# A change to a kernel

A Trainium2 kernel in raw Bass. Each change is traced through the code before it is run; then its result is given, and at the end why.

## The inputs

From the reference program:

~~~python
D_MODEL = 1024
BATCH = 1
SEQ = 256
DEPTH = 2
HEAD_DIM = 64
RWKV_DIM = 3 * D_MODEL // 8
CONV_DIM = D_MODEL // 4
ATTN_DIM = D_MODEL - RWKV_DIM - CONV_DIM
RWKV_HEADS = RWKV_DIM // HEAD_DIM
CONV_GROUPS = CONV_DIM // HEAD_DIM
ATTN_HEADS = ATTN_DIM // HEAD_DIM
DECAY_LORA = 32
ICLR_LORA = 32
VRES_LORA = 16
GATE_LORA = 64
RWKV_IN = 3 * RWKV_DIM + DECAY_LORA + ICLR_LORA + GATE_LORA
CONV_IN = 3 * CONV_DIM
ATTN_IN = 3 * ATTN_DIM
N_IN = RWKV_IN + CONV_IN + ATTN_IN
CONV_WIDTH = 3
DILATED_PATTERNS = ((128, 1), (512, 4), (2048, 16))
ATTN_BLOCK = 128
DIL_SPAN = ATTN_BLOCK * 16
ROPE_THETA = 10000.0
D_FF = 3584
N_EXPERTS = 8
TOP_K = 2
MOE_BLOCK = 128
N_DENSE = (DEPTH + 1) // 2
N_MOE = DEPTH // 2
NORM_EPS = 1e-6
GN_EPS = 64e-5
kernel_name = 'hybrid_rwkv7_shortconv_dilatedattn_moe'
~~~

The reference program's inputs, by name, type and shape:

~~~text
x: float32 [1, 256, 1024]
mix_norm: float32 [2, 1024]
w_in: float32 [2, 1024, 3200]
tshift_mu: float32 [2, 1280]
vres_w_in: float32 [1, 1024, 16]
vres_mu: float32 [1, 16]
vres_v0: float32 [1, 384]
vres_v2: float32 [1, 16, 384]
decay_w0: float32 [2, 384]
decay_w2: float32 [2, 32, 384]
iclr_a0: float32 [2, 384]
iclr_a2: float32 [2, 32, 384]
gate_g2: float32 [2, 64, 384]
k_k: float32 [2, 384]
k_a: float32 [2, 384]
r_k: float32 [2, 6, 64]
ln_x_w: float32 [2, 384]
ln_x_b: float32 [2, 384]
conv_w: float32 [2, 3, 256]
conv_out_norm: float32 [2, 4, 64]
q_norm: float32 [2, 64]
k_norm: float32 [2, 64]
attn_out_norm: float32 [2, 6, 64]
w_o: float32 [2, 1024, 1024]
ffn_norm: float32 [2, 1024]
dense_wg: float32 [1, 1024, 3584]
dense_wu: float32 [1, 1024, 3584]
dense_wd: float32 [1, 3584, 1024]
router: float32 [1, 1024, 8]
moe_wg: float32 [1, 8, 1024, 3584]
moe_wu: float32 [1, 8, 1024, 3584]
moe_wd: float32 [1, 8, 3584, 1024]
~~~

## The kernel

This version passes the check below. Parts that the changes do not touch are left out, as marked.

~~~python
from collections import namedtuple
from contextlib import ExitStack
import numpy as np
import concourse.bass as bass
from concourse import mybir
F32 = mybir.dt.float32
F32R = mybir.dt.float32r
I32 = mybir.dt.int32
U32 = mybir.dt.uint32
U8 = mybir.dt.uint8
ALU = mybir.AluOpType
ACT = mybir.ActivationFunctionType
AX = mybir.AxisListType
P = 128
D = 1024
T = 256
L = 2
# ... lines 18 to 25 left out
NE = 8
C = 64
NC = T // C
CW = 512
NJ = F // CW
HALF = KT * CW // 2
SLOTS = 6
DEEP = 12
FIRST_OVER = 4
# ... lines 35 to 41 left out
SEL_ROWS = 12
SEL_STEP = 32
SEL_GROUPS = (3, 2)
# ... lines 45 to 51 stand in the diff
PARAM_COLS = {}
_at = 0
for _name, _n in (("mix_norm", 8), ("mu", 10), ("w0", 3), ("a0", 3), ("k_k", 3), ("k_a", 3), ("r_k", 3), ("ln_w", 3),
                  ("ln_b", 3), ("conv_w", 6), ("conv_g", 2), ("q_g", 1), ("k_g", 1), ("out_g", 3), ("ffn_norm", 8),
                  ("vres_mu", 1), ("vres_v0", 3)):
# ... lines 57 to 63 stand in the diff
    def put(name, a):
        at, n = CONST_COLS[name]
        c[:a.shape[0], at:at + n] = a
# ... lines 67 to 79 left out
    seen = np.zeros((T, T))
    for window, dil in ((128, 1), (512, 4), (2048, 16)):
        seen += (q >= k) & (q - k <= window) & ((q - k) % dil == 0)
    bias = np.where(seen > 0, np.log(np.maximum(seen, 1)), -1e30)
# ... lines 84 to 89 stand in the diff
    for t in range(6):
# ... lines 91 to 103 left out
def decoder_trunk(nc, x, consts, masks, params, lora, vres_v2, w_in, w_tail, w_o, dense_wg, dense_wu, dense_wd,
                  router, gains, moe_wg, moe_wu, moe_wd, out):
    with ExitStack() as ctx:
        def sem(name):
            return ctx.enter_context(nc.semaphore(name))
        ring = ctx.enter_context(nc.sbuf_tensor("ring", [P, SLOTS, HALF], F32))
        ARENA = 26220
        arena = ctx.enter_context(nc.sbuf_tensor("arena", [P, ARENA], F32))
        mask8 = ctx.enter_context(nc.sbuf_tensor("mask8", [P, 12 * C], U8))
        EXTRA = 3072
# ... lines 114 to 121 stand in the diff
        acts_lo = ctx.enter_context(nc.sbuf_tensor("acts_lo", [P, KT * T], F32R))
        da_hi = ctx.enter_context(nc.sbuf_tensor("da_hi", [P, 4 * T], F32R))
        da_lo = ctx.enter_context(nc.sbuf_tensor("da_lo", [P, 4 * T], F32R))
        psum = ctx.enter_context(nc.psum_tensor("bank", [P, 8, 512], F32))
        bank = [psum[:, b, :] for b in range(8)]
# ... lines 127 to 132 left out
            def take(self, n):
                a = self.at
                self.at += n
                assert self.at <= self.size, (self.at, self.size)
                return self.ap[:, a:a + n]
# ... lines 138 to 146 left out
        rms, eps, gn_eps = small[:, 300:302], small[:, 302:303], small[:, 303:304]
        conv_rms = small[:, 304:312]
        x_sums, root_of = small[:, 312:314], small[:, 314:315]
# ... lines 150 to 193 left out
        moe = Region(arena[:, phase:ARENA], ARENA - phase)
# ... lines 195 to 202 left out
        yg = hT.rearrange("p k t -> p (k t)")[:, 0:D]
        token_gate = moe.take(4 * NE).rearrange("p (b e n) -> p b e n", b=2, e=NE)
        slot_gates = moe.take(2)
# ... lines 206 to 212 stand in the diff
        ahead_of = moe.take(NE * NE).rearrange("p (e f) -> p e f", e=NE)
        in_place = moe.take(NE * NE).rearrange("p (q e) -> p q e", q=NE)
# ... lines 215 to 228 left out
        def const(name, rows=P):
            at, n = CONST_COLS[name]
            return cst[0:rows, at:at + n]
# ... lines 232 to 234 left out
        def spread(ap, n):
            return ap.rearrange("p (a m) -> p a m", a=1).to_broadcast([ap.shape[0], n, ap.shape[1]])
        def stretch(ap, n):
            return ap.rearrange("p (m a) -> p m a", a=1).to_broadcast([ap.shape[0], ap.shape[1], n])
# ... lines 239 to 266 left out
        selin = const("selin").rearrange("p (t m) -> p t m", t=6)
        selout = const("selout", SEL_GROUPS[0] * SEL_STEP).rearrange("p (t m) -> p t m", t=6)
        lmask = mask8[:, :].rearrange("p (a l m) -> p a l m", a=2, l=6)
        eye = const("eye")
# ... lines 271 to 277 left out
        lo_ready = sem("lo_ready")
# ... lines 279 to 387 left out
        flag_ready = sem("flag_ready")
        rows_out = sem("rows_out")
        gain_in = sem("gain_in")
        router_set = sem("router_set")
        ht_ready = sem("ht_ready")
        hot_ready = sem("hot_ready")
        row_squared = sem("row_squared")
        pairs_done = sem("pairs_done")
        gate_ready = sem("gate_ready")
        out_set = sem("out_set")
        ga_done = sem("ga_done")
        ga_kept = sem("ga_kept")
        ga_low = sem("ga_low")
        raw_read = sem("raw_read")
        raw_kept = sem("raw_kept")
        sl_done = sem("sl_done")
        ac_ready = sem("ac_ready")
# ... lines 405 to 408 left out
        yg_kept = sem("yg_kept")
# ... lines 410 to 438 left out
        MOE0 = 2 * DENSE0 + 4 * 3 * NJ
# ... lines 440 to 453 left out
        ORDER = [("g", 0), ("u", 0)]
# ... lines 455 to 457 left out
        stream = []
# ... lines 459 to 472 left out
        slot_of, count_of, before = [], [], []
# ... lines 474 to 483 left out
        halves = {item[:4]: n for n, item in enumerate(stream)}
        EXPERT = [(kind, j, hf) for kind, j in ORDER for hf in range(2)]
        PER_E = len(EXPERT)
        FILLS = PER_E // SLOTS
        assert PER_E % SLOTS == 0
        e_slot = [(at_slot + i) % SLOTS for i in range(PER_E)]
# ... lines 490 to 500 stand in the diff
            EXPERT_B += [(kind, _j, hf) for hf in range(2) for kind in "gu"]
# ... lines 502 to 519 stand in the diff
            return slot_tile(slot).rearrange("p (k c) -> p k c", k=KT // 2)
# ... lines 521 to 531 left out
        def _(sp):
# ... lines 533 to 540 left out
            for n, (kind, l, j, hf, _) in enumerate(stream):
# ... lines 542 to 554 left out
                if n == 3:
                    sp.dma_start(mask_in, masks).then_inc(inputs_in, 16)
                    sp.dma_start(lora_w, lora.rearrange("l p n -> p l n")).then_inc(inputs_in, 16)
                    sp.dma_start(v2w[0:16, :], vres_v2).then_inc(inputs_in, 16)
                    sp.dma_start(router_w, router.rearrange("(k p) n -> p k n", p=P)).then_inc(inputs_in, 16)
            WEIGHTS = {"g": moe_wg, "u": moe_wu, "d": moe_wd}
# ... lines 561 to 596 stand in the diff
                    load_expert(0, EXPERT[i], e_slot[i])
                with sp.Fori(0, NE - 1) as e:
                    done = e * PIECES_E + 2 * base
                    for i in range(AHEAD, PER_E + AHEAD):
                        sp.wait_ge(lo_ready, done + 2 * (i - SLOTS + 1))
                        load_expert(e + i // PER_E, EXPERT[i % PER_E], e_slot[i % PER_E])
# ... lines 603 to 609 stand in the diff
        @block.gpsimd
        def _(pool):
            pool_steps = [0]
            def then(ins):
                pool_steps[0] += 1
                ins.then_inc(pool_step, 1)
                pool.wait_ge(pool_step, pool_steps[0])
# ... lines 617 to 639 left out
            for l in range(L):
# ... lines 641 to 645 left out
                pool.tensor_tensor(by_six(gram[2]), by_six(gram[2]), spread(const("incl"), 2 * HEADS),
                                   ALU.mult).then_inc(raw_masked, 1)
# ... lines 648 to 651 left out
# ... lines 652 to 679 stand in the diff
                return pe.matmul(out_, lhsT, rhs, start=start, stop=stop)
# ... lines 681 to 852 left out
                def place(b, h, c, q):
                    return bank[b + h % 2][q * C:(q + 1) * C, (c // 2 * NRT + h // 2) * C:(c // 2 * NRT + h // 2 + 1) * C]
# ... lines 855 to 1202 left out
                    def down(j, pieces=range(4)):
                        pe.wait_ge(da_low, j + 1)
                        for q in pieces:
                            pe.wait_ge(lo_ready, DENSE0 + 4 * place_of[("d", j)] + q + 1)
                            down_piece(j, q, range(KT)).then_inc(pc_free, 1)
# ... lines 1208 to 1237 left out
            mm(bank[6][:, 8:16], ones, sel[:, 0:8], False, True)
# ... lines 1239 to 1266 stand in the diff
                b = bank[(0 if kind == "g" else 2) + j % 2]
                for q in range(4):
                    pe.wait_ge(lo_ready, seen.pieces + (MOE0 + 4 * place_of[(kind, j)] + q + 1))
                    if kind == "g" and j == 0 and q % 2 == 0:
                        pe.wait_ge(ga_low, seen.low_x + (q // 2 + 1))
                    for i in range(2):
                        k = 2 * q + i
                        ks, cs = slice(k * P, (k + 1) * P), slice(i * CW, (i + 1) * CW)
                        last_ = three(b[:, :], xg_hi[:, ks], xg_lo[:, ks], w_hi[:, q, cs], w_lo[:, q, cs],
# ... lines 1276 to 1288 left out
            def down(j, seen):
                pe.wait_ge(at_low, seen.turned_kept + (j + 1))
                for q in range(4):
                    pe.wait_ge(lo_ready, seen.pieces + (MOE0 + 4 * place_of[("d", j)] + q + 1))
                    for hf in range(2):
                        last_ = down_half(j, q, hf)
                    last_.then_inc(pc_free, 1)
                    if j == NJ - 2 and q == 2:
                        turn(NJ - 1, seen)
            def full_chunks(seen):
                for j in range(1, NJ):
                    column_chunk("g", j, seen)
                    turn(j - 1, seen)
                    column_chunk("u", j, seen)
                    down(j - 1, seen)
# ... lines 1304 to 1329 left out
            def half_chunks(seen):
                for j in range(1, NJ):
# ... lines 1332 to 1334 left out
                    pe.wait_ge(ac_ready, seen.acts + j)
                    down_rows(j - 1, 0, seen)
# ... lines 1337 to 1379 stand in the diff
                with pe.Fori(0, NE - 1) as e:
# ... lines 1381 to 1384 left out
                    column_chunk("u", 0, over_seen(e + 1))
# ... lines 1386 to 1392 stand in the diff
                over_pass()
        @block.scalar
        def _(act):
            steps = [0]
            def then(ins):
                steps[0] += 1
                ins.then_inc(act_step, 1)
                act.wait_ge(act_step, steps[0])
# ... lines 1401 to 1597 left out
            def dense_split(kind, j, pieces=range(4)):
                for q in pieces:
                    n = halves[(kind, 0, j, q // 2)]
                    if q % 2 == 0:
                        act.wait_ge(ring_in[slot_of[n]], count_of[n])
                    act.wait_ge(pc_free, DENSE0 + 4 * place_of[(kind, j)] + q + 1)
                    copy(w_hi[:, q, :], ring[:, slot_of[n], q % 2 * PIECE:(q % 2 + 1) * PIECE]).then_inc(
                        hi_ready, 1)
            def split(kind, j, seen, pieces=range(4)):
                for q in pieces:
                    c = 4 * place_of[(kind, j)] + q
                    h = c // 2
                    if q % 2 == 0:
                        act.wait_ge(ring_in[seen.slots[h]], seen.fills + seen.counts[h])
                    act.wait_ge(pc_free, seen.pieces + (MOE0 + c + 1))
                    raw = slot_tile(seen.slots[h])[:, c % 2 * PIECE:(c % 2 + 1) * PIECE]
                    copy(w_hi[:, q, :], raw).then_inc(hi_ready, 1)
            for l in range(L):
# ... lines 1616 to 1656 left out
                for kind, n in [("cm", n) for n in (4, 5, 6, 7, 12, 13, 14, 15)]:
                    keep_unit(l, kind, n)
                    if (kind, n) == ("cm", 5):
# ... lines 1660 to 1662 left out
                        act.activation(w65, w65, ACT.Exp, scale=-DECAY).then_inc(w_ready, 1)
# ... lines 1664 to 1666 left out
                    if n in (7, 12, 13, 14):
                        split_out(l, (7, 12, 13, 14).index(n))
# ... lines 1669 to 1678 stand in the diff
                    norm(1, (wo_added, 0, 2), lambda pieces: dense_split("g", 0, pieces))
# ... lines 1680 to 1683 left out
                if l == 0:
# ... lines 1685 to 1706 left out
# ... lines 1707 to 1712 stand in the diff
            def gathered(seen):
                for f in range(2):
                    act.wait_ge(ga_done, seen.turned_x + (f + 1))
                    copy(xg_hi[:, f * CW:(f + 1) * CW], bank[1 + 2 * f][:, :]).then_inc(ga_kept, 1)
            def silu(j, seen):
                act.wait_ge(pc_free, seen.pieces + (MOE0 + 4 * (place_of[("g", j)] + 1) + PIECES))
                if j >= 2:
                    act.wait_ge(ac_ready, seen.acts + (j - 1))
                act.activation(sil_b[j % 2], bank[j % 2][:, :], ACT.Silu).then_inc(sl_done, 1)
# ... lines 1722 to 1724 left out
            def full_chunks(seen):
                for j in range(1, NJ):
# ... lines 1727 to 1730 left out
                    split("d", j - 1, seen)
# ... lines 1732 to 1743 stand in the diff
            def keep_raw(j, seen):
                act.wait_ge(raw_read, seen.halves + (place_b[("u", j, 1)] + 1))
                copy(raw_b[j % 2], bank[j % 2][:, :]).then_inc(raw_kept, 1)
            def half_silu(j, seen):
                act.wait_ge(at_done, seen.turned + (j + 1))
                if j >= 2:
# ... lines 1750 to 1783 stand in the diff
                split("u", 0, over_seen(0))
                silu(0, over_seen(0))
                with act.Fori(0, NE - 1) as e:
# ... lines 1787 to 1798 stand in the diff
                over_pass()
        @block.vector
        def _(dve):
            steps = [0]
            def then(ins):
                steps[0] += 1
                ins.then_inc(dve_step, 1)
                dve.wait_ge(dve_step, steps[0])
# ... lines 1807 to 2030 left out
            def dense_split(kind, j, pieces=range(4)):
                for q in pieces:
                    n = halves[(kind, 0, j, q // 2)]
                    dve.wait_ge(hi_ready, DENSE0 + 4 * place_of[(kind, j)] + q + 1)
                    TT(w_lo[:, q, :], ring[:, slot_of[n], q % 2 * PIECE:(q % 2 + 1) * PIECE],
                       w_hi[:, q, :].bitcast(F32), ALU.subtract).then_inc(lo_ready, 1)
            def split(kind, j, seen, pieces=range(4)):
                for q in pieces:
                    c = 4 * place_of[(kind, j)] + q
                    dve.wait_ge(hi_ready, seen.pieces + (MOE0 + c + 1))
                    raw = slot_tile(seen.slots[c // 2])[:, c % 2 * PIECE:(c % 2 + 1) * PIECE]
                    TT(w_lo[:, q, :], raw, w_hi[:, q, :].bitcast(F32), ALU.subtract).then_inc(lo_ready, 1)
# ... lines 2043 to 2046 left out
            for l in range(L):
# ... lines 2048 to 2135 left out
                for i in range(NRT):
                    STT(aT[:, i, :].rearrange("p (c t) -> p c t", c=NC),
                        kk[:, i, :].rearrange("p (c t) -> p c t", c=NC), -1.0, w65[:, i, :, 0:C],
# ... lines 2139 to 2146 stand in the diff
                    else:
                        dve.wait_ge(pc_free, PIECES + WO0[l] + KT)
# ... lines 2149 to 2156 stand in the diff
                    def dense_multiply(j):
# ... lines 2158 to 2214 left out
            def normal_rows(hf):
# ... lines 2216 to 2219 left out
                last.then_inc(ht_ready, 1)
            dve.wait_ge(gain_in, 16)
# ... lines 2222 to 2232 stand in the diff
                then(TT(per(others), counts, stretch(const("token"), NE), ALU.add))
# ... lines 2234 to 2237 left out
            def order_experts():
# ... lines 2239 to 2257 stand in the diff
                TS(flag[:, :], cmax, 0.0, None, ALU.is_gt).then_inc(flag_ready, 1)
                dve.wait_ge(flag_ready, 1)
# ... lines 2260 to 2264 left out
            def work_out_gates():
# ... lines 2266 to 2270 left out
                then(TT(per(cand), per(second), stretch(g2, NE), ALU.mult))
# ... lines 2272 to 2284 stand in the diff
                    fs = slice(f * CW, (f + 1) * CW)
                    TT(xg_lo[:, fs], bank[1 + 2 * f][:, :], xg_hi[:, fs].bitcast(F32), ALU.subtract).then_inc(ga_low, 1)
            def multiply(j, seen):
                dve.wait_ge(sl_done, seen.silus + (j + 1))
                dve.wait_ge(pc_free, seen.pieces + (MOE0 + 4 * (place_of[("u", j)] + 1) + PIECES))
# ... lines 2290 to 2312 left out
            def half_multiply(j, seen):
# ... lines 2314 to 2379 stand in the diff
# ... lines 2380 to 2387 left out
        return np.concatenate([v, v], axis=1).reshape(L, P, 1)
# ... lines 2389 to 2426 left out
~~~

## The check

Each version is built for the chip and then run in the instruction-level simulator with its race detector on. The run must end, and the outputs must be finite and agree with the reference within bounds. A version can fail by a data race, a semaphore race, a deadlock, NaN or inf, wrong values, a read of memory that it has not written, or a refusal by the build. The simulator fills memory that was never written with NaN and refuses most reads of bytes that still belong to an earlier tile.

## Change 1, to the kernel above

~~~diff
--- before.py
+++ after.py
@@ -45,7 +45,7 @@
 CONST_COLS = {}
 _at = 0
 for _name, _n in (("ident", P), ("ones", P), ("pair", P), ("cos", T), ("sin", T), ("strict", C),
-                  ("incl", C), ("eye", C), ("bias", 3 * P), ("iota", P), ("tri", P), ("token", 2), ("selin", 6 * SEL_STEP), ("selout", 6 * P)):
+                  ("incl", C), ("eye", C), ("bias", 3 * P), ("iota", P), ("tri", P), ("token", 2), ("place", NE), ("selin", 6 * SEL_STEP), ("selout", 6 * P)):
     CONST_COLS[_name] = (_at, _n)
     _at += _n
 N_CONST = _at
@@ -57,7 +57,9 @@
     PARAM_COLS[_name] = (_at, _n)
     _at += _n
 N_PARAM = _at
-PAIRS = NE // 2
+SEATS = tuple({"A": P, "B": C}[kind] for kind in "BABABAAB")
+FULL = SEATS.count(P)
+assert len(SEATS) == NE and SEATS[0] == C
 Seen = namedtuple("Seen", "pieces slots counts fills turned_x low_x acts turned turned_kept silus outs pairs halves raws")
 def constant_tables():
     c = np.zeros((P, N_CONST), np.float32)
@@ -84,6 +86,12 @@
     put("bias", np.concatenate([bias[:P, :P], bias[P:, :]], axis=1))
     put("iota", np.tile(i, (P, 1)))
     put("tri", i[:, None] < i[None, :])
+    place, at = np.zeros(NE), {P: 0, C: FULL}
+    for q in range(1, NE):
+        place[q] = at[SEATS[q]]
+        at[SEATS[q]] += 1
+    place[0] = NE - 1
+    put("place", np.tile(place, (P, 1)))
     put("token", np.stack([i, i + P], axis=1))
     selin = np.zeros((P, 6, SEL_STEP))
     selout = np.zeros((SEL_GROUPS[0] * SEL_STEP, 6, P))
@@ -114,8 +122,7 @@
         spare = ctx.enter_context(nc.sbuf_tensor("spare", [P, EXTRA], F32))
         flag = ctx.enter_context(nc.sbuf_tensor("flag", [P, 1], I32))
         order_id = ctx.enter_context(nc.sbuf_tensor("order_id", [P, NE], I32))
-        to_row = ctx.enter_context(nc.sbuf_tensor("to_row", [P, 1], U32))
-        to_half = ctx.enter_context(nc.sbuf_tensor("to_half", [P, 1], U32))
+        to_row = [ctx.enter_context(nc.sbuf_tensor(f"to_row{n}", [P, 1], U32)) for n in range(2)]
         w_hi = ctx.enter_context(nc.sbuf_tensor("w_hi", [P, PIECES, PIECE], F32R))
         w_lo = ctx.enter_context(nc.sbuf_tensor("w_lo", [P, PIECES, PIECE], F32R))
         acts_hi = ctx.enter_context(nc.sbuf_tensor("acts_hi", [P, KT * T], F32R))
@@ -206,7 +213,7 @@
         rank_sums = moe.take(3 * NE)
         act_b = [xT.rearrange("p k t -> p (k t)")[:, n * CW:(n + 1) * CW] for n in range(2)]
         sil_b = [xT.rearrange("p k t -> p (k t)")[:, n * CW:(n + 1) * CW] for n in range(2, 4)]
-        hot_full, hot_half = (moe.take(2 * P).rearrange("p (b s) -> p b s", b=2) for _ in range(2))
+        hot = [moe.take(2 * P).rearrange("p (b s) -> p b s", b=2) for _ in range(2)]
         raw_b = [spare[:, n * CW:(n + 1) * CW] for n in range(2)]
         yb = moe.take(CW)
         load_key, places, places_id, room, over_room = (moe.take(NE) for _ in range(5))
@@ -490,11 +497,9 @@
         PIECES_E = 2 * PER_E
         e_count = [16 * (filled[e_slot[i]] + i // SLOTS + 1) for i in range(PER_E)]
         e_before = [user[e_slot[i]] for i in range(SLOTS)]
-        DEEP_FILLS = 2 * PER_E // DEEP
-        assert 2 * PER_E % DEEP == 0
         deep_filled = filled + [0] * (DEEP - SLOTS - 3) + [1] * 3
-        p_slot = [(e_slot[:SLOTS] + list(range(SLOTS, DEEP)))[i % DEEP] for i in range(2 * PER_E)]
-        p_count = [16 * (deep_filled[p_slot[i]] + i // DEEP + 1) for i in range(2 * PER_E)]
+        p_slot = [(e_slot[:SLOTS] + list(range(SLOTS, DEEP)))[i % DEEP] for i in range(NE * PER_E)]
+        p_count = [16 * (deep_filled[p_slot[i]] + i // DEEP + 1) for i in range(NE * PER_E)]
         place_of = {key: i for i, key in enumerate(ORDER)}
         EXPERT_B = []
         for _j in range(NJ):
@@ -502,18 +507,17 @@
             EXPERT_B += [("d", _j - 1, hf) for hf in range(2) if _j]
         EXPERT_B += [("d", NJ - 1, hf) for hf in range(2)]
         place_b = {key: i for i, key in enumerate(EXPERT_B)}
-        def full_seen(r):
-            return Seen(r * PIECES_E, p_slot[:PER_E], p_count[:PER_E], r * (16 * DEEP_FILLS), r * 3, r * 2, r * (2 * NJ), r * (2 * NJ), r * NJ,
-                        r * (2 * NJ), r * 3, r, r * PER_E, r * NJ)
-        def half_seen(r):
-            return Seen(r * PIECES_E + PIECES_E, p_slot[PER_E:], p_count[PER_E:], r * (16 * DEEP_FILLS), r * 3 + 2, r * 2 + 2,
-                        r * (2 * NJ) + NJ, r * (2 * NJ) + NJ, r * NJ + NJ, r * (2 * NJ) + NJ, r * 3 + 2, r,
-                        r * PER_E, r * NJ)
+        def seen_before(q):
+            a, b = SEATS[:q].count(P), SEATS[:q].count(C)
+            at = slice(q * PER_E, (q + 1) * PER_E)
+            return Seen(a * PIECES_E, p_slot[at], p_count[at], 0, a * 2 + b, a * 2, q * NJ, q * NJ, a * NJ, q * NJ,
+                        a * 2 + b, q, b * PER_E, b * NJ)
         def over_seen(e):
-            a = full_seen(PAIRS)
-            return Seen(e * PIECES_E + a.pieces, e_slot, e_count, e * (16 * FILLS) + a.fills, e * 2 + a.turned_x, e * 2 + a.low_x,
-                        e * NJ + a.acts, e * NJ + a.turned, e * NJ + a.turned_kept, e * NJ + a.silus, e * 2 + a.outs,
-                        e + a.pairs, a.halves, a.raws)
+            a = seen_before(NE)
+            over_fills = 16 * (p_slot.count(e_slot[0]))
+            return Seen(e * PIECES_E + a.pieces, e_slot, e_count, e * (16 * FILLS) + over_fills, e * 2 + a.turned_x,
+                        e * 2 + a.low_x, e * NJ + a.acts, e * NJ + a.turned, e * NJ + a.turned_kept, e * NJ + a.silus,
+                        e * 2 + a.outs, e + a.pairs, a.halves, a.raws)
         def slot_tile(slot):
             return ring[:, slot, :] if slot < SLOTS else deep_slots[slot - SLOTS]
         def half_cols(slot):
@@ -561,36 +565,35 @@
             def load_expert(e, half, slot):
                 kind, j, hf = half
                 fetch(slot, WEIGHTS[kind][e][j, hf]).then_inc(ring_in[slot], 16)
-            def wait_read(r, i):
-                if i < PER_E:
-                    sp.wait_ge(lo_ready, MOE0 + r * PIECES_E + 2 * (i + 1))
+            def wait_read(n):
+                q, i = n // PER_E, n % PER_E
+                seen = seen_before(q)
+                if SEATS[q] == P:
+                    sp.wait_ge(lo_ready, MOE0 + seen.pieces + 2 * (i + 1))
                 else:
-                    sp.wait_ge(raw_read, r * PER_E + i - PER_E + 1)
-            def pair_pass():
-                for r in range(PAIRS):
-                    for i, half in enumerate(EXPERT + EXPERT_B):
-                        if r == 0 and i == PER_E:
-                            sp.wait_ge(flag_ready, 1)
-                        if i % PER_E == 0:
-                            q = 2 * r + i // PER_E
-                            e = sp.value_load(order_id[0:1, q:q + 1], min_val=0, max_val=NE - 1) if q else 0
-                        if i >= DEEP:
-                            wait_read(r, i - DEEP)
-                        elif r:
-                            wait_read(r - 1, i - DEEP + 2 * PER_E)
-                        elif i < SLOTS:
-                            sp.wait_ge(*stream[e_before[i]][4])
-                            if e_slot[i] >= FIRST_OVER:
+                    sp.wait_ge(raw_read, seen.halves + i + 1)
+            def first_pass():
+                for q in range(NE):
+                    if q == 1:
+                        sp.wait_ge(flag_ready, 1)
+                    e = sp.value_load(order_id[0:1, q:q + 1], min_val=0, max_val=NE - 1) if q else 0
+                    for i, half in enumerate(EXPERT if SEATS[q] == P else EXPERT_B):
+                        n = q * PER_E + i
+                        if n >= DEEP:
+                            wait_read(n - DEEP)
+                        elif n < SLOTS:
+                            sp.wait_ge(*stream[e_before[n]][4])
+                            if e_slot[n] >= FIRST_OVER:
                                 mixers_done(L - 1)
                         else:
                             mixers_done(L - 1)
                             sp.wait_ge(y_low, KT * L)
-                        load_expert(e, half, p_slot[i])
+                        load_expert(e, half, p_slot[n])
             AHEAD = EXPERT.index(("d", 0, 0)) + 1
             def over_pass():
-                base = MOE0 // 2 + PAIRS * PER_E
+                base = MOE0 // 2 + FULL * PER_E
                 for i in range(SLOTS):
-                    wait_read(PAIRS - 1, 2 * PER_E - 1)
+                    wait_read(NE * PER_E - 1)
                     load_expert(0, EXPERT[i], e_slot[i])
                 for i in range(SLOTS, AHEAD):
                     sp.wait_ge(lo_ready, 2 * (base + i - SLOTS + 1))
@@ -603,7 +606,7 @@
                 for i in range(AHEAD, PER_E):
                     sp.wait_ge(lo_ready, 2 * (base + (NE - 1) * PER_E + i - SLOTS + 1))
                     load_expert(NE - 1, EXPERT[i], e_slot[i])
-            pair_pass()
+            first_pass()
             over_full = sp.value_load(flag[0:1, 0:1])
             with sp.If(over_full > 0):
                 over_pass()
@@ -652,28 +655,27 @@
                 convolution(l)
                 pool.wait_ge(tt_done, 10 * l + 10)
                 pool.memset(y_cross[0:C, 0:RW], 0.0).then_inc(yc_zero, 1)
-            def add_rows(seen, done):
+            def add_rows(index, seen, done):
                 pool.wait_ge(gate_ready, seen.pairs + 1)
                 pool.wait_ge(yg_kept, seen.outs + 2)
-                pool.indirect_dma_start(out, bass.IndirectOffsetOnAxis(to_row[:, :], 0), yg, None,
+                pool.indirect_dma_start(out, bass.IndirectOffsetOnAxis(index[:, :], 0), yg, None,
                                         compute_op=ALU.add).then_inc(rows_out, 16)
                 pool.wait_ge(rows_out, 16 * (done + 1))
-            def add_halves(seen, done):
+            def add_halves(index, seen, done):
                 pool.wait_ge(gate_ready, seen.pairs + 1)
                 pool.wait_ge(yg_kept, seen.outs + 1)
                 pool.indirect_dma_start(out.rearrange("t (h d) -> (t h) d", h=2),
-                                        bass.IndirectOffsetOnAxis(to_half[:, :], 0), yb, None,
+                                        bass.IndirectOffsetOnAxis(index[:, :], 0), yb, None,
                                         compute_op=ALU.add).then_inc(rows_out, 16)
                 pool.wait_ge(rows_out, 16 * (done + 1))
             pool.wait_ge(out_set, 16)
-            for r in range(PAIRS):
-                add_rows(full_seen(r), 2 * r)
-                add_halves(half_seen(r), 2 * r + 1)
+            for q in range(NE):
+                (add_rows if SEATS[q] == P else add_halves)(to_row[q % 2], seen_before(q), q)
             pool.wait_ge(flag_ready, 1)
             over_full = pool.value_load(flag[0:1, 0:1])
             with pool.If(over_full > 0):
                 for e in range(NE):
-                    add_rows(over_seen(e), NE + e)
+                    add_rows(to_row[0], over_seen(e), NE + e)
         @block.tensor
         def _(pe):
             def mm(out_, lhsT, rhs, start=True, stop=True):
@@ -1239,28 +1241,28 @@
             mm(bank[6][:, 16:24], ones, sel[:, 0:8], True, False)
             mm(bank[6][:, 16:24], ones, sel[:, 8:16], False, True).then_inc(rank_done, 1)
             keep_awake(7, 1)
-            def gather(hots, tokens_ready=False):
+            def gather(hots, rows):
                 pe.wait_ge(hot_ready, hots)
                 for f in range(2):
-                    if tokens_ready:
-                        pe.wait_ge(ht_ready, f + 1)
                     for i in range(4):
                         k = 4 * f + i
                         for b in range(2):
                             last_ = mm(bank[1 + 2 * f][:, i * P:(i + 1) * P], h_tok[:, b, k * P:(k + 1) * P],
-                                       hot_full[:, b, :], b == 0, b == 1)
+                                       rows[:, b, :], b == 0, b == 1)
                     last_.then_inc(ga_done, 1)
-            def gather_half(hots):
+            def gather_half(hots, rows, tokens_ready=False):
                 pe.wait_ge(hot_ready, hots)
                 for k in range(KT):
+                    if tokens_ready and k % 4 == 0:
+                        pe.wait_ge(ht_ready, k // 4 + 1)
                     for b in range(2):
                         last_ = mm(bank[1][:, k * C:(k + 1) * C], h_tok[:, b, k * P:(k + 1) * P],
-                                   hot_half[:, b, 0:C], b == 0, b == 1)
+                                   rows[:, b, 0:C], b == 0, b == 1)
                 last_.then_inc(ga_done, 1)
-            def slot_pairs(e, hot, at):
+            def slot_pairs(e, rows, at):
                 for b in range(2):
-                    last_ = mm(bank[7][:, at:at + 2], hot[:, b, :], token_gate[:, b, e, :], b == 0, b == 1)
-                return last_
+                    last_ = mm(bank[7][:, at:at + 2], rows[:, b, :], token_gate[:, b, e, :], b == 0, b == 1)
+                last_.then_inc(pairs_done, 1)
             def column_chunk(kind, j, seen):
                 if j >= 2:
                     pe.wait_ge(ac_ready, seen.acts + (j - 1))
@@ -1337,43 +1339,38 @@
                     if j == NJ - 1:
                         turn_half(j, seen)
                     down_rows(j - 1, 1, seen)
-            def pair(r, first_one=False, last_one=False):
-                full, half_ = full_seen(r), half_seen(r)
-                full_chunks(full)
-                gather_half(r * 2 + 3)
-                if not first_one:
-                    pe.wait_ge(gate_ready, full.pairs)
-                slot_pairs(r * 2, hot_full, 0)
-                slot_pairs(r * 2 + 1, hot_half, 2).then_inc(pairs_done, 1)
-                down(NJ - 1, full)
-                pe.wait_ge(ga_kept, half_.turned_x + 1)
-                for hf in range(2):
-                    half_columns(0, hf, half_)
-                pe.wait_ge(yg_kept, full.outs + 2)
-                half_chunks(half_)
-                if not last_one:
-                    gather(r * 2 + 4)
-                pe.wait_ge(ac_ready, half_.acts + NJ)
-                for hf in range(2):
-                    down_rows(NJ - 1, hf, half_)
-                if not last_one:
-                    column_chunk("g", 0, full_seen(r + 1))
-                    column_chunk("u", 0, full_seen(r + 1))
-                    pe.wait_ge(yg_kept, half_.outs + 1)
-            def pair_pass():
-                gather(1, True)
-                column_chunk("g", 0, full_seen(0))
-                column_chunk("u", 0, full_seen(0))
-                pair(0, first_one=True)
-                with pe.Fori(1, PAIRS - 1) as r:
-                    pair(r)
-                pair(PAIRS - 1, last_one=True)
+            def expert(q):
+                seen, after = seen_before(q), seen_before(q + 1)
+                (full_chunks if SEATS[q] == P else half_chunks)(seen)
+                if q + 1 < NE:
+                    (gather if SEATS[q + 1] == P else gather_half)(q + 3, hot[(q + 1) % 2])
+                if q >= 2:
+                    pe.wait_ge(gate_ready, q - 1)
+                slot_pairs(q, hot[q % 2], q % 2 * 2)
+                if SEATS[q] == P:
+                    down(NJ - 1, seen)
+                else:
+                    pe.wait_ge(ac_ready, seen.acts + NJ)
+                    for hf in range(2):
+                        down_rows(NJ - 1, hf, seen)
+                if q + 1 < NE:
+                    begin(q + 1)
+                    pe.wait_ge(yg_kept, after.outs)
+            def begin(q):
+                seen = seen_before(q)
+                if SEATS[q] == P:
+                    column_chunk("g", 0, seen)
+                    column_chunk("u", 0, seen)
+                else:
+                    pe.wait_ge(ga_kept, seen.turned_x + 1)
+                    for hf in range(2):
+                        half_columns(0, hf, seen)
             def over_start(e, hots):
-                gather(hots)
+                gather(hots, hot[0])
                 pe.wait_ge(gate_ready, over_seen(e).pairs)
-                slot_pairs(e, hot_full, 0).then_inc(pairs_done, 1)
+                slot_pairs(e, hot[0], 0)
             def over_pass():
-                hots = 2 * PAIRS + 2
+                hots = NE + 2
                 over_start(0, hots)
                 column_chunk("g", 0, over_seen(0))
                 column_chunk("u", 0, over_seen(0))
@@ -1386,7 +1383,10 @@
                     pe.wait_ge(yg_kept, over_seen(e).outs + 2)
                 full_chunks(over_seen(NE - 1))
                 down(NJ - 1, over_seen(NE - 1))
-            pair_pass()
+            gather_half(1, hot[0], True)
+            begin(0)
+            for q in range(NE):
+                expert(q)
             pe.wait_ge(flag_ready, 1)
             over_full = pe.value_load(flag[0:1, 0:1])
             with pe.If(over_full > 0):
@@ -1669,10 +1669,8 @@
                 recurrence(l)
                 if l:
                     act.dma_start(gain_rows, gains).then_inc(gain_in, 16)
-                    split("g", 0, full_seen(0), range(0, 2))
                     for hf in range(2):
                         keep_rows(hf)
-                    split("g", 0, full_seen(0), range(2, 4))
                     act.wait_ge(ss_ready, 4)
                     act.activation(rms, rms, ACT.Sqrt, bias=eps, scale=1.0 / D).then_inc(rt_ready, 1)
                 else:
@@ -1707,6 +1705,7 @@
                     dense_split("d", NJ - 1)
             act.wait_ge(route_act, 1)
             act.activation(top_gap, top_gap, ACT.Exp).then_inc(route_exp, 1)
+            act.activation(root_of, eps, ACT.Silu)
             def write_rows():
                 act.wait_ge(act_turned, 4)
                 act.dma_start(out.rearrange("(b p) d -> p b d", p=P), x_tok).then_inc(out_set, 16)
@@ -1732,12 +1731,12 @@
                 split("d", NJ - 1, seen, range(0, TURN_AT))
                 turned(NJ - 1, seen)
                 split("d", NJ - 1, seen, range(TURN_AT, 4))
-            def keep_out(seen):
+            def keep_out(q, seen):
                 act.wait_ge(pc_free, seen.pieces + (MOE0 + PIECES_E + PIECES))
                 act.wait_ge(gate_ready, seen.pairs + 1)
                 for hf in range(2):
                     act.activation(yg[:, hf * 512:(hf + 1) * 512], bank[4 + hf][:, :], ACT.Identity,
-                                   scale=slot_gates[:, 0:1]).then_inc(yg_kept, 1)
+                                   scale=slot_gates[:, q:q + 1]).then_inc(yg_kept, 1)
             def half_x(seen):
                 act.wait_ge(ga_done, seen.turned_x + 1)
                 copy(xb.rearrange("p k t -> p (k t)"), bank[1][:, :]).then_inc(ga_kept, 1)
@@ -1750,34 +1749,39 @@
                     act.wait_ge(ac_ready, seen.acts + (j - 1))
                 act.activation(sil_t[j % 2], bank[6][:, :].rearrange("p (q g t) -> p q g t", q=4, g=2)[:, :, 0, :],
                                ACT.Silu).then_inc(sl_done, 1)
-            def keep_half_out(seen):
+            def keep_half_out(q, seen):
                 act.wait_ge(raw_read, seen.halves + PER_E)
-                act.activation(yb, bank[4][:, :], ACT.Identity, scale=slot_gates[:, 1:2]).then_inc(yg_kept, 1)
-            def pair(r, last_one):
-                full, half_ = full_seen(r), half_seen(r)
-                full_chunks(full)
-                half_x(half_)
-                keep_out(full)
-                keep_raw(0, half_)
-                for j in range(1, NJ):
-                    half_silu(j - 1, half_)
-                    keep_raw(j, half_)
-                half_silu(NJ - 1, half_)
-                if not last_one:
-                    gathered(full_seen(r + 1))
-                    split("g", 0, full_seen(r + 1))
-                keep_half_out(half_)
-                if not last_one:
-                    split("u", 0, full_seen(r + 1))
-                    silu(0, full_seen(r + 1))
-            def pair_pass():
-                gathered(full_seen(0))
-                write_rows()
-                split("u", 0, full_seen(0))
-                silu(0, full_seen(0))
-                with act.Fori(0, PAIRS - 1) as r:
-                    pair(r, False)
-                pair(PAIRS - 1, True)
+                act.wait_ge(gate_ready, seen.pairs + 1)
+                act.activation(yb, bank[4][:, :], ACT.Identity, scale=slot_gates[:, q:q + 1]).then_inc(yg_kept, 1)
+            def expert(q):
+                seen = seen_before(q)
+                if SEATS[q] == P:
+                    full_chunks(seen)
+                else:
+                    for j in range(1, NJ):
+                        half_silu(j - 1, seen)
+                        keep_raw(j, seen)
+                    half_silu(NJ - 1, seen)
+                if q + 1 < NE:
+                    begin(q + 1)
+                last = [n for n in range(q) if SEATS[n] == SEATS[q]][-1:]
+                if last:
+                    act.wait_ge(rows_out, 16 * (last[0] + 1))
+                (keep_out if SEATS[q] == P else keep_half_out)(q % 2, seen)
+                if q + 1 < NE:
+                    go_on(q + 1)
+            def begin(q):
+                if SEATS[q] == P:
+                    gathered(seen_before(q))
+                    split("g", 0, seen_before(q))
+                else:
+                    half_x(seen_before(q))
+            def go_on(q):
+                if SEATS[q] == P:
+                    split("u", 0, seen_before(q))
+                    silu(0, seen_before(q))
+                else:
+                    keep_raw(0, seen_before(q))
             def over_pass():
                 gathered(over_seen(0))
                 split("g", 0, over_seen(0))
@@ -1787,12 +1791,16 @@
                     full_chunks(over_seen(e))
                     gathered(over_seen(e + 1))
                     split("g", 0, over_seen(e + 1))
-                    keep_out(over_seen(e))
+                    keep_out(0, over_seen(e))
                     split("u", 0, over_seen(e + 1))
                     silu(0, over_seen(e + 1))
                 full_chunks(over_seen(NE - 1))
-                keep_out(over_seen(NE - 1))
-            pair_pass()
+                keep_out(0, over_seen(NE - 1))
+            begin(0)
+            write_rows()
+            go_on(0)
+            for q in range(NE):
+                expert(q)
             act.wait_ge(flag_ready, 1)
             over_full = act.value_load(flag[0:1, 0:1])
             with act.If(over_full > 0):
@@ -2139,8 +2147,6 @@
                         ALU.mult, ALU.mult)
                 TT(bT, a_gate, inv_w, ALU.mult).then_inc(rw_ready, 1)
                 recurrence(l)
-                first_pieces = (lambda pieces: split("g", 0, full_seen(0), pieces)) if l else (
-                    lambda pieces: dense_split("g", 0, pieces))
                 for j in range(4):
                     if j < 3:
                         dve.wait_ge(wo_done, 3 * l + j + 1)
@@ -2149,8 +2155,8 @@
                     two = xT[:, 2 * j:2 * j + 2, :]
                     TT(two, two, bank[WO_BANKS[j]][:, :].rearrange("p (k t) -> p k t", k=2), ALU.add).then_inc(
                         wo_added, 1)
-                    if j in (0, 2):
-                        first_pieces(range(j // 2, j // 2 + 1))
+                    if l == 0 and j in (0, 2):
+                        dense_split("g", 0, range(j // 2, j // 2 + 1))
                 dve.wait_ge(wo_added, 4 * l + 4)
                 if l == 0:
                     norm(1, 0, "ffn_norm", lambda pieces: dense_split("g", 0, pieces))
@@ -2222,11 +2228,10 @@
             normal_rows(0)
             dve.wait_ge(rank_done, 1)
             then(STT(rank_first, per(bank[6][:, 0:16])[:, :, 0], 1.0, per(sel)[:, :, 0], ALU.add, ALU.mult))
-            STT(hot_full, spread(const("iota"), 2), 1.0, stretch(rank_first, P), ALU.add,
+            STT(hot[0][:, :, 0:C], spread(const("iota")[:, 0:C], 2), 1.0, stretch(rank_first, C), ALU.add,
                 ALU.is_equal).then_inc(hot_ready, 1)
             normal_rows(1)
             TS(rank_sums, bank[6][:, 0:3 * NE], 1.0, None, ALU.mult)
-            split("g", 0, full_seen(0), range(2, 3))
             def finish_ranks():
                 others = cand
                 counts = rank_sums[:, 16:24].rearrange("p (b e) -> p b e", b=1).to_broadcast([P, 2, NE])
@@ -2239,19 +2244,16 @@
                 row = const("iota")[:, 0:NE]
                 counts = rank_sums[:, 16:24]
                 then(STT(load_key, counts, float(NE), row, ALU.mult, ALU.subtract))
-                then(TS(load_key[:, 0:1], load_key[:, 0:1], float(4 * T * NE), None, ALU.add))
+                then(TS(load_key[:, 0:1], load_key[:, 0:1], -float(4 * T * NE), None, ALU.add))
                 then(TT(ahead_of, spread(load_key, NE), stretch(load_key, NE), ALU.is_gt))
                 then(dve.tensor_reduce(places, ahead_of, AX.X, ALU.add))
-                place_row = row.rearrange("p (a r u) -> p r a u", a=2, u=1).to_broadcast([P, PAIRS, 2, NE])
-                then(TT(in_place.rearrange("p (r a) e -> p r a e", a=2),
-                        places.rearrange("p (a b e) -> p a b e", a=1, b=1).to_broadcast([P, PAIRS, 2, NE]), place_row,
-                        ALU.is_equal))
+                then(TT(in_place, spread(places, NE), stretch(const("place"), NE), ALU.is_equal))
             def name_experts():
                 row = const("iota")[:, 0:NE]
                 then(TT(ahead_of, in_place, spread(row, NE), ALU.mult))
                 then(dve.tensor_reduce(places_id, ahead_of, AX.X, ALU.add))
                 then(dve.tensor_copy(order_id[:, :], places_id))
-                then(TS(room, places, PAIRS - 0.5, float(P - C), ALU.is_lt, ALU.mult))
+                then(TS(room, places, FULL - 0.5, float(P - C), ALU.is_lt, ALU.mult))
                 then(TS(room, room, float(C), None, ALU.add))
                 then(TT(over_room, rank_sums[:, 16:24], room, ALU.subtract))
                 then(dve.tensor_reduce(cmax, over_room, AX.X, ALU.max))
@@ -2272,13 +2274,17 @@
                 then(TT(gates, gates, cand, ALU.add))
             def by_expert(e):
                 return per(rank_of)[:, :, e]
-            def place_full(e):
-                TT(hot_full, spread(const("iota"), 2), stretch(by_expert(e), P), ALU.is_equal).then_inc(hot_ready, 1)
-            def place_half(e):
-                TT(hot_half.rearrange("p b (h s) -> p b h s", h=2),
+            def place(q, ready=0):
+                if ready:
+                    dve.wait_ge(pairs_done, ready)
+                if SEATS[q] == P:
+                    return place_full(q, q % 2)
+                TT(hot[q % 2].rearrange("p b (h s) -> p b h s", h=2),
                    const("iota")[:, 0:C].rearrange("p (a b s) -> p a b s", a=1, b=1).to_broadcast([P, 2, 2, C]),
-                   by_expert(e).rearrange("p (b h s) -> p b h s", h=1, s=1).to_broadcast([P, 2, 2, C]),
+                   by_expert(q).rearrange("p (b h s) -> p b h s", h=1, s=1).to_broadcast([P, 2, 2, C]),
                    ALU.is_equal).then_inc(hot_ready, 1)
+            def place_full(e, n):
+                TT(hot[n], spread(const("iota"), 2), stretch(by_expert(e), P), ALU.is_equal).then_inc(hot_ready, 1)
             def gathered(seen, halves_=range(2)):
                 for f in halves_:
                     dve.wait_ge(ga_kept, seen.turned_x + (f + 1))
@@ -2314,66 +2320,62 @@
                 dve.wait_ge(sl_done, seen.silus + (j + 1))
                 TT(act_t[j % 2], sil_t[j % 2], bank[6][:, :].rearrange("p (q g t) -> p q g t", q=4, g=2)[:, :, 1, :],
                    ALU.mult).then_inc(ac_ready, 1)
-            def read_pairs(seen, written):
+            def read_pairs(n, seats, seen, written):
                 dve.wait_ge(pairs_done, seen.pairs + 1)
                 if written is not None:
                     dve.wait_ge(rows_out, written)
-                dve.tensor_copy(to_row[:, :], bank[7][:, 0:1])
-                TS(to_half[:, :], bank[7][:, 2:3], 2.0, const("pair")[:, C:C + 1], ALU.mult, ALU.add)
-                dve.tensor_copy(slot_gates, bank[7][:, 0:4].rearrange("p (a n) -> p a n", a=2)[:, :, 1]).then_inc(
-                    gate_ready, 1)
-            def pair(r, hooks, written, last_one=False):
-                full, half_ = full_seen(r), half_seen(r)
-                full_chunks(full, hooks)
-                read_pairs(full, written)
-                for j in range(NJ):
-                    half_multiply(j, half_)
-                    if j == 2 and not last_one:
-                        place_full(r * 2 + 2)
-                if not last_one:
-                    gathered(full_seen(r + 1))
-                    split("g", 0, full_seen(r + 1))
-                    split("u", 0, full_seen(r + 1))
-                    split("g", 1, full_seen(r + 1))
+                if seats == P:
+                    dve.tensor_copy(to_row[n][:, :], bank[7][:, 2 * n:2 * n + 1])
+                else:
+                    TS(to_row[n][:, :], bank[7][:, 2 * n:2 * n + 1], 2.0, const("pair")[:, C:C + 1], ALU.mult, ALU.add)
+                dve.tensor_copy(slot_gates[:, n:n + 1], bank[7][:, 2 * n + 1:2 * n + 2]).then_inc(gate_ready, 1)
+            def expert(q, hooks):
+                seen = seen_before(q)
+                if SEATS[q] == P:
+                    full_chunks(seen, hooks)
+                    read_pairs(q % 2, SEATS[q], seen, 16 * (q - 1) if q >= 2 else None)
+                else:
+                    for j in range(NJ):
+                        half_multiply(j, seen)
+                        if j in hooks:
+                            hooks[j]()
+                    read_pairs(q % 2, SEATS[q], seen, 16 * (q - 1) if q >= 2 else None)
+                if q + 1 < NE and SEATS[q + 1] == P:
+                    begin(seen_before(q + 1))
+            def begin(seen):
+                gathered(seen)
+                split("g", 0, seen)
+                split("u", 0, seen)
+                split("g", 1, seen)
             def set_orders():
                 in_order(per(rank_of), rank)
                 in_order(token_gate[:, :, :, 1], gates)
             def place_first():
                 TS(token_gate[:, :, :, 0], stretch(const("token"), NE), 1.0, None, ALU.mult)
-                place_full(0)
-                place_half(1)
-            def pair_pass():
-                gathered(full_seen(0))
-                split("g", 0, full_seen(0), range(3, 4))
-                split("u", 0, full_seen(0))
-                split("g", 1, full_seen(0))
-                dve.wait_ge(ga_done, 2)
-                pair(0, {2: finish_ranks, 3: order_experts, 4: name_experts, 5: work_out_gates,
-                         6: lambda: (set_orders(), place_first())}, None)
-                with dve.Fori(1, PAIRS - 1) as r:
-                    pair(r, {6: lambda: place_half(r * 2 + 1)}, r * 32)
-                pair(PAIRS - 1, {6: lambda: place_half(2 * PAIRS - 1)}, (PAIRS - 1) * 32, True)
+                dve.wait_ge(ga_done, 1)
+                place(0)
+                place(1)
+            def first_pass():
+                expert(0, {0: finish_ranks, 1: order_experts, 2: name_experts, 3: work_out_gates,
+                           4: lambda: (set_orders(), place_first())})
+                for q in range(1, NE):
+                    at = 6 if SEATS[q] == P else 2
+                    expert(q, {at: lambda: place(q + 1, q)} if q + 1 < NE else {})
             def over_pass():
-                dve.wait_ge(pairs_done, PAIRS)
+                dve.wait_ge(pairs_done, NE)
                 then(TT(per(rank_of), per(rank), spread(room, 2), ALU.subtract))
                 TS(token_gate[:, :, :, 1], per(gates), 1.0, None, ALU.mult)
-                place_full(0)
-                gathered(over_seen(0))
-                split("g", 0, over_seen(0))
-                split("u", 0, over_seen(0))
-                split("g", 1, over_seen(0))
-                read_pairs(over_seen(0), 16 * NE)
+                place_full(0, 0)
+                begin(over_seen(0))
+                read_pairs(0, P, over_seen(0), 16 * NE)
                 with dve.Fori(0, NE - 1) as e:
                     dve.wait_ge(pairs_done, over_seen(e).pairs + 1)
-                    place_full(e + 1)
+                    place_full(e + 1, 0)
                     full_chunks(over_seen(e))
-                    gathered(over_seen(e + 1))
-                    split("g", 0, over_seen(e + 1))
-                    split("u", 0, over_seen(e + 1))
-                    split("g", 1, over_seen(e + 1))
-                    read_pairs(over_seen(e + 1), e * 16 + 16 * (NE + 1))
+                    begin(over_seen(e + 1))
+                    read_pairs(0, P, over_seen(e + 1), e * 16 + 16 * (NE + 1))
                 full_chunks(over_seen(NE - 1))
-            pair_pass()
+            first_pass()
             over_full = dve.value_load(flag[0:1, 0:1])
             with dve.If(over_full > 0):
                 over_pass()
~~~

### Trace

1. Hunks in order.
 - Tables: new constant `place` (8 columns); `SEATS` = B A B A B A A B (B is 64 slots, A is 128), so `FULL` = 4; `PAIRS` goes.
 - `to_row`/`to_half` become `to_row[0..1]`; `hot_full`/`hot_half` become `hot[0..1]`.
 - `p_slot`/`p_count` cover NE*PER_E halves; `seen_before(q)` replaces `full_seen`/`half_seen`; `over_seen` is rebased.
 - sync: `wait_read`, `first_pass`.
 - gpsimd: index argument, one add per q on `rows_out`.
 - tensor: `gather`, `gather_half`, `slot_pairs` (bank 7, columns 0:2 or 2:4), `expert`, `begin`; the first gather is now a half one.
 - scalar: early `split("g", 0)` calls removed; a Silu into `root_of`; `expert`/`begin`/`go_on`; `rows_out` waits.
 - vector: early splits removed; `hot[0][:, :, 0:C]`; new sort; `place`, `read_pairs`, `expert`, hooks 0 to 4.

2. Does the sort fill the seats? Expert 0's key has 8192 taken off, so its `places` is 7, and `place[0]` = 7. A seats q=1,3,5,6 get places 0..3; B seats 2,4,7 get 4,5,6. `room` uses `places < 3.5`, giving 128 to exactly those four. `in_place` is [P,8,8] from `spread(places)` and `stretch(const("place"))`, so the shapes agree.

3. Weight ring. F = 3584 gives NJ = 7, hence PER_E = 42. 336 halves over 12 slots is 28 fills each. Half n waits for n-12. For n=12, `wait_read(0)` takes `raw_read >= 1`, since q=0 is B. For n=54, `wait_read(42)` is q=1 and takes `lo_ready >= MOE0 + 0 + 2`. For the last, n=335, `wait_read(323)` is q=7, i=29: `raw_read >= 126 + 30`. The overflow pass waits for half 335 and offsets counts by 16*28. These agree.

4. Hot buffers. `hot_ready` is 1 from `rank_first`, 2 and 3 from `place(0)`, `place(1)`, and q+3 from `place(q+1)`. PE's `gather...(q + 3, hot[(q + 1) % 2])` matches at q=0 (3) and q=6 (9). Could `place(2)` overwrite `hot[0]` early? It waits `pairs_done >= 1`, which is `slot_pairs(0)`, the last reader. `place(0)` waits `ga_done >= 1`. The reuse is ordered. The upper columns of `hot[0]` are not read before `place(0)`, because `gather_half` takes `0:C`.

5. Bank 7, gates and indices. `slot_pairs(q)` waits `gate_ready >= q-1`, covering only `read_pairs(q-2)`. Could it collide with `read_pairs(q-1)` in the same bank? It follows expert q's chunks on PE, whose `ac_ready` waits need vector multiplies issued after `read_pairs(q-1)`. That separates them. `slot_gates` and `to_row` column q%2 are rewritten after `rows_out >= 16*(q-1)`, meaning add q-2 finished and its `yg_kept` before it.

6. Outputs. `keep_out` waits `rows_out >= 16*(last+1)`: at q=3, last=1, so 32. The pool waits after every add, so 32 means both adds landed. No shared-count ambiguity appears.

7. Deadlock at the first seam: PE's `gather(3, hot[1])` needs vector hook 4, after `half_multiply(4)`. PE's `half_chunks` runs through its own j=6 without needing `hot_ready`, so vector reaches the hook. `read_pairs(0)` then waits `slot_pairs(0)`, which follows that gather. No cycle. A to A (q=5 to 6): `begin(6)` follows `read_pairs(5)`, which needs only `slot_pairs(5)`; ACT's `keep_out` needs `gate_ready` 6. It proceeds.

8. Removed splits and what they ordered. The vector engine reads bank 6 in `TS(rank_sums, bank[6][:, 0:3 * NE], 1.0, None, ALU.mult)`. Before, the first expert was full, and the piece `split("g", 0, full_seen(0), range(2, 3))` right after that read incremented `lo_ready`. PE's first `column_chunk` waited for that `lo_ready`, so everything PE did later came after the bank 6 read. What replaces it now that expert 0 is a half one?

9. Following PE at q=0: `gather_half(1, hot[0], True)` waits `hot_ready >= 1`, incremented before `normal_rows(1)`, then `ht_ready` 1 and 2. `ht_ready` 2 is the last increment inside `normal_rows(1)`, which is issued before the `rank_sums` read. `begin(0)` waits `ga_kept >= 1`, from ACT's `half_x`, which itself waits on `ga_done`. Then come `half_columns(0)`, which raises `raw_read`, and ACT's `keep_raw(0)`, which raises `raw_kept`. ACT's `write_rows` waits `act_turned >= 4`; its producer is not printed, but it gates the residual rows, not the rank counts. None of the printed waits follows the `TS` on bank 6.

10. Does PE write bank 6 then? `half_silu` reads `bank[6]` as `(q g t)` and `half_multiply` reads the other half, so `turn_half(0)` writes the whole bank, columns 0:24 included, before the first of those reads. Its body is not printed. A wait there on `ac_ready`, `at_low` or `at_done` through `seen` has a base of zero at q=0; in the old version a half expert always came after a full one, with bases such as acts = 7. The first printed PE wait that needs vector work after the `TS` is `pe.wait_ge(ac_ready, seen.acts + j)` with j=1, before `down_rows(0)`; `ac_ready` 1 needs `half_multiply(0)`, which reads what `turn_half(0)` wrote. So it cannot come before that write.

11. The finding: the vector read of `bank[6][:, 0:24]` and PE's write of bank 6 at expert 0 have no printed order. The Trainium skill's PSUM page says engines must be semaphore-guarded by bank, since the hardware does not arbitrate. In practice the short read probably finishes long before, but that is only time.

12. Remaining places. `const("place")` adds 8 columns to the constants; their buffer is among the unprinted lines, so no sum can be formed. The Silu into `root_of` runs on ACT with `eps`, legal operands; other users of `root_of` are not printed. `xb` is now written earlier, and its home is not printed. `hot[0][:, :, 0:C]` against `spread(iota[:,0:C], 2)` and `stretch(rank_first, C)` is [P,2,64] throughout.

13. Weighing: seats, slots, counts and hot buffers close. What stays open is bank 6, where, with expert 0 now a half one, no printed edge is left from the `rank_sums` read to PE's first turn. The forecast is a data race reported on bank 6 between that read and the first turn. The doubt is the unprinted body of `turn_half`.

Verdict before the run: it fails with a data race (chance of passing: 32 in 100).

### Result

The version failed with a data race.

~~~text
PsumBankConflict: PSUM bank conflict (core 0): PE WRITE(bank) and the earlier DVE READ(bank) both use PSUM bank 6, partitions 0-31, and nothing orders them: the earlier instruction is DVE instruction #616 and engine PE is only synchronized with DVE instructions through #615.
Prior Instruction I-16821 : DVE TensorScalarPtr out=[dt.float32@arena_set+24364:[[26220, 128], [1, 24]]] in=[dt.float32@bank_set+3072:[[4096, 128], [1, 24]], 1] op0=AluOpType.mult reverse0=False op1=AluOpType.bypass reverse1=False apply_transpose=False is_tensor_scalar_addr=False is_scalar_tensor_tensor=False is_tensor_tensor_scan=False negate_second_output=False 
Current Instruction I-7516 :  PE Matmult wait:S[raw_kept]>=1 out=[dt.float32@bank_set+3072:[[4096, 128], [1, 128]]] in=[dt.float32@arena_set:[[26220, 128], [1, 128]], dt.float32@spare_set:[[3072, 128], [1, 128]]] start_tensor_calc=True stop_tensor_calc=True is_transpose=True tile_size=(128, 128) tile_position=(0, 0) 
~~~

## Trying a fix

Step 11 found this fault. In the message, DVE #616 is `TS(rank_sums, ...)`: it reads 24 columns at byte 3072 of `bank_set`, bank 6. PE's matmul waiting `raw_kept` >= 1 is the first turn; its `ht_ready` 2 edge reaches #615 only. A wait on the read itself is missing.

~~~diff
--- before.py
+++ after.py
@@ -1386,4 +1386,5 @@
             gather_half(1, hot[0], True)
             begin(0)
+            pe.wait_ge(ht_ready, 3)
             for q in range(NE):
                 expert(q)
@@ -2232,5 +2233,5 @@
                 ALU.is_equal).then_inc(hot_ready, 1)
             normal_rows(1)
-            TS(rank_sums, bank[6][:, 0:3 * NE], 1.0, None, ALU.mult)
+            TS(rank_sums, bank[6][:, 0:3 * NE], 1.0, None, ALU.mult).then_inc(ht_ready, 1)
             def finish_ranks():
                 others = cand
~~~

The read now raises `ht_ready` to 3, and PE waits for 3 before `expert(0)`, hence before the first turn. The vector engine needs nothing from that turn to reach the read, so no cycle arises. The third increment follows the two that the gather's waits count, on the same engine, and no count elsewhere moves. The remaining risk is a fault hidden behind this one, in unprinted homes such as `xb` or in a later seam; the printed counts close. Chance of passing: 77 in 100.

The patched version passed the check.

The patched version passed, so the order from the `rank_sums` read to PE's first turn was what the version lacked; it was not run on a chip. The patch cures the fault and adds one wait before `expert(0)`; no printed part of the change is given up. In the cause, "at byte 3072 of `bank_set`" is false: `bank_set+3072` counts fp32 elements, 6 * 512, which is bank 6. That `ht_ready` 2 is #615 rests on left-out lines of `normal_rows`.

## Why change 1 failed

The rule is the Trainium skill's PSUM one: accesses by different engines to one bank and quadrant need a semaphore between them. Before the change, the split issued behind the read raised `lo_ready`, and PE's first `column_chunk` waited for that.

A chip is exposed too: the PSUM page says the hardware does not arbitrate, and a PE write meeting a VectorE read raises `PSUM_COLLISION` and can return wrong data. How often the timing would allow it is not run.

The trace in hindsight. The forecast was right. Steps 8 to 11 decided it.

One clause was false. Step 7 says that `read_pairs(5)` needs only `slot_pairs(5)`, but it also waits for `rows_out` >= 16 * 4 = 64, that is, adds 0 to 3; the patched version keeps that wait and ends, so it closes no cycle.

Step 10 rested on the unprinted body of `turn_half`; the message settles that doubt, showing a transpose into bank 6 whose only wait is on `raw_kept`. Step 11's remark that the read "probably finishes long before" is a guess, not run. Step 12's doubts about `root_of`, `xb` and the constants' space caused no failure in the patched version, which keeps those lines.

To carry over. When a change removes a compute instruction that increments a semaphore, list the compute instructions issued before it on that in-order engine, PSUM accesses above all, and find which remaining increment, on each of those or on a later compute instruction or drain of that engine, the next conflicting access on another engine waits for, directly or through a third engine. In PSUM, any access by another engine to the same bank and quadrant conflicts.
